# A change to a kernel

A Trainium2 kernel in Tile. Each change is traced through the code before it is run; then its result is given, and at the end why.

## The inputs

From the reference program:

~~~python
D_MODEL = 1024
BATCH = 1
SEQ = 256
DEPTH = 2
CHUNK = 64
N_META = 16
CONV_WIDTH = 31
POOL_WINDOWS = (2, 4, 8, 16)
N_POOL_GROUPS = len(POOL_WINDOWS)
POOL_GROUP = D_MODEL // N_POOL_GROUPS
D_FF = 2816
N_EXPERTS = 8
TOP_K = 2
D_FF_EXPERT = 3584
N_MIX_A = (DEPTH + 1) // 2
N_MIX_B = DEPTH // 2
N_DENSE = (DEPTH + 1) // 2
N_MOE = DEPTH // 2
RMS_EPS = 1e-6
LN_EPS = 1e-5
DEPTH_2 = 1
HEAD_DIM = 64
NSA_HEADS = 8
NSA_KV_GROUPS = 2
NSA_HPG = NSA_HEADS // NSA_KV_GROUPS
NSA_WIDTH = NSA_HEADS * HEAD_DIM
NSA_KV_WIDTH = NSA_KV_GROUPS * HEAD_DIM
CMP_LEN = 32
CMP_STRIDE = 16
CMP_HIDDEN = 2 * HEAD_DIM
SLC_BLOCK = 64
SLC_TOPN = 16
WINDOW = 512
MOBA_HEADS = 8
MOBA_WIDTH = MOBA_HEADS * HEAD_DIM
MOBA_BLOCK = 256
MOBA_TOPK = 3
TOTAL_HEADS = NSA_HEADS + MOBA_HEADS
Q_CHUNK = 32
COL_WIDTHS = (NSA_WIDTH, 6 * NSA_KV_WIDTH, 3 * NSA_HEADS, NSA_WIDTH, 3 * MOBA_WIDTH, MOBA_WIDTH, 2 * D_MODEL)
DEPTH_3 = 1
LRU_W = 256
LRU_BLOCKS = 4
LRU_BLOCK_W = LRU_W // LRU_BLOCKS
def setup_inputs(seed=0):
    out = dict(first_inputs(seed))
    for name, value in second_inputs(seed + 1).items():
        if name != "x":
            out[name + "_2"] = value
    for name, value in third_inputs(seed + 2).items():
        if name != "x":
            out[name + "_3"] = value
    return out
def setup_inputs(seed=0):
    import zlib
    import numpy as np
    out = dict(_drawn_inputs(seed))
    spreads = {}
    factors = {'cmp_pe_k_2': 8.0,
     'norm_mix_g_3': 5.151,
     'lru_ba_3': 26.22,
     'lru_bx_3': 8.0,
     'mlstm_ig_b_3': 64.0,
     'norm_ffn_g_3': 5.549,
     'final_norm_g_3': 7.673}
    for name, (base, spread) in spreads.items():
        noise = np.random.default_rng([zlib.crc32(name.encode()), seed]).standard_normal(out[name].shape)
        drawn = base * np.exp(spread * noise) if base else spread * noise
        out[name] = __import__('jax').numpy.asarray(drawn.astype(out[name].dtype))
    for name, factor in factors.items():
        out[name] = (out[name] * factor).astype(out[name].dtype)
    return out
~~~

## The kernel

This version passes the check below. Parts that the changes do not touch are left out, as marked.

~~~python
from contextlib import ExitStack
import concourse.bass as bass
import concourse.tile as tile
from concourse import mybir
F32 = mybir.dt.float32
F32R = mybir.dt.float32r
I32 = mybir.dt.int32
AF = mybir.ActivationFunctionType
OP = mybir.AluOpType
AX = mybir.AxisListType
PSUM = bass.MemoryType.PSUM
P = 128
D = 1024
KC = D // P
SEQ = 256
NMETA = 16
T0 = SEQ + NMETA
TAPS = 31
FF = 2816
NE = 8
FE = 3584
HD = 64
BIG = 1e30
def f(x):
    return x.bitcast(F32)
class Kit:
    def __init__(self, ctx, tc):
# ... lines 28 to 34 stand in the diff
        nc = self.nc
        jp = self.const.tile([P, P], F32, name="jp")
        nc.gpsimd.iota(jp, pattern=[[1, P]], base=0, channel_multiplier=-1,
                       allow_small_or_imprecise_dtypes=True)
        self.ident = self.const.tile([P, P], F32, name="ident")
        nc.vector.tensor_scalar(self.ident, jp, 0.0, None, op0=OP.is_equal)
        self.identr = self.const.tile([P, P], F32R, name="identr")
        nc.vector.tensor_copy(self.identr, self.ident)
        self.upper = self.const.tile([P, P], F32, name="upper")
        nc.vector.tensor_scalar(self.upper, jp, 0.0, None, op0=OP.is_gt)
        self.jp = jp
        self.slots = self.const.tile([P, 2 * P], F32, name="slots")
        nc.gpsimd.iota(self.slots, pattern=[[1, 2 * P]], base=0, channel_multiplier=0,
                       allow_small_or_imprecise_dtypes=True)
        self.mean_w = self.const.tile([P, P], F32, name="mean_w")
        nc.vector.memset(self.mean_w, 1.0 / D)
        self.ones = self.const.tile([P, P], F32, name="ones")
        nc.vector.memset(self.ones, 1.0)
        self.eps = self.const.tile([P, 2], F32, name="eps")
        nc.vector.memset(self.eps[:, 0:1], 1e-6)
        nc.vector.memset(self.eps[:, 1:2], 1e-5)
    def mm_tile(self, shape, name="mm"):
        self.turn = 1 - self.turn if self.wide else 0
        return self.ps.tile(shape, F32, tag=("mm", "sc")[self.turn], name=name, bufs=2)
    def sc_tile(self, shape, name="sc"):
        return self.ps.tile(shape, F32, tag="sc", name=name, bufs=2)
    def acc_tile(self, shape, name="acc"):
        return self.ps.tile(shape, F32, tag="acc", name=name, bufs=2)
    def tp_tile(self, shape, dt=F32, name="tp"):
        return self.ps.tile(shape, dt, tag="tp", name=name, bufs=2)
    def stream(self, parts, key=None, turn=False):
        raw = self.pre.pop(key, None) if key is not None else None
        return self.parts_of(self.load(parts) if raw is None else raw, turn)
    def load(self, parts):
        nc = self.nc
        if not isinstance(parts, (list, tuple)):
            parts = [parts]
        if parts[0].shape[1] == KC:
# ... lines 73 to 79 stand in the diff
                nc.sync.dma_start(raw[:, :, at:at + v.shape[2]], v)
                at += v.shape[2]
            else:
                nc.sync.dma_start(raw[:, at:at + v.shape[1], :], v)
                at += v.shape[1]
        return raw
    def parts_of(self, raw, turn=False):
        nc = self.nc
        _, a, n = raw.shape
        hi = self.hip.tile([P, a, n], F32R, tag="whi", name="whi")
        lo = self.lop.tile([P, a, n], F32R, tag="wlo", name="wlo")
        if turn:
            for y in range(2):
                r, h, l = (t[:, :, y * P:(y + 1) * P].rearrange("p a (x d) -> p a x d", x=2) if t is raw else
                           t.rearrange("p a (x y d) -> p a x y d", x=2, y=2)[:, :, :, y, :]
                           for t in (raw, hi, lo))
                nc.scalar.copy(h, r)
                nc.vector.tensor_sub(l, r, f(h))
            return hi, lo
        step = -(-a // self.pieces)
        for k in range(0, a, step):
            ks = slice(k, min(k + step, a))
            nc.scalar.copy(hi[:, ks, :], raw[:, ks, :])
            nc.vector.tensor_sub(lo[:, ks, :], raw[:, ks, :], f(hi[:, ks, :]))
        return hi, lo
    def mm3(self, out, lhi, llo, rhi, rlo, start, stop):
        mm = self.nc.tensor.matmul
        mm(out, lhi, rhi, start=start, stop=False)
        mm(out, lhi, rlo, start=False, stop=False)
        mm(out, llo, rhi, start=False, stop=stop)
    def split(self, hi, lo, src):
        self.nc.scalar.copy(hi, src)
# ... lines 112 to 117 left out
    def load_vectors(self, name, queue, groups):
# ... lines 119 to 121 left out
        at = 0
        with self.tc.tile_pool(name=name + "r", bufs=1, reuse_waits="tile") as pool:
# ... lines 124 to 126 left out
            for names, ap in groups:
                for k, n in enumerate(names):
# ... lines 129 to 150 left out
    def warm(self, func, after, square=False):
# ... lines 152 to 187 left out
        ps = self.tp_tile([P, 2, P])
        self.nc.tensor.matmul(ps, self.ones, d, start=True, stop=True)
# ... lines 190 to 199 left out
        whi, wlo = w
# ... lines 201 to 209 left out
        ps = [self.mm_tile([P, n], name=f"pr{i}") for i in range(2)]
        done = 0
        for whi, wlo in ws:
# ... lines 213 to 228 left out
        ps = [[(self.mm_tile if i else self.acc_tile)([P, 512], name=f"po{i}{h}") for h in range(2)]
              for i in range(2)]
# ... lines 231 to 244 left out
def first_dense(K, I, xT, r1):
    tc, nc = K.tc, K.nc
    with ExitStack() as s0:
        main = s0.enter_context(tc.tile_pool(name="l0", bufs=1, reuse_waits="tile"))
# ... lines 249 to 251 left out
        with ExitStack() as s1:
            inp = s1.enter_context(tc.tile_pool(name="inp", bufs=1, reuse_waits="tile"))
# ... lines 254 to 275 left out
        with tc.tile_pool(name="conv", bufs=1, reuse_waits="tile") as cv:
            conformer(K, I, cv, uhi, ulo, r)
        r = main.tile([P, T0], F32, name="r2")
        with tc.tile_pool(name="ffn0", bufs=1, reuse_waits="tile") as fp:
# ... lines 280 to 320 left out
def conformer(K, I, cv, uhi, ulo, r):
# ... lines 322 to 359 left out
    for t in range(4):
# ... lines 361 to 363 left out
        def ev_g(j, ps):
            sg = cv.tile([P, T0], F32, name="sg", bufs=2)
            nc.vector.tensor_mul(sg, ps, r)
            nc.scalar.activation(sg, sg, AF.Sigmoid, bias=K.v("b_g", 2 * t + j))
            sig[j] = sg
# ... lines 369 to 393 left out
    ps = K.mm_tile([P, T0])
# ... lines 395 to 398 left out
    for i in range(c):
        nc.vector.tensor_sub(y[:, i, :], y[:, i, :], m0)
        K.add_square(cv, ss, y[:, i, :], i, tag="sg")
# ... lines 402 to 406 left out
    K.add_square(cv, ss, y[:, c, :], c, tag="sg")
# ... lines 408 to 420 left out
def gate_up_cols(K, pool, wg_of, wu_of, uhi, ulo, r, hhi, hlo, n):
    nc = K.nc
    for t in range(FF // 256):
        wg = K.stream(wg_of(t))
        wu = K.stream(wu_of(t))
        sg = {}
        def ev_g(j, ps):
# ... lines 428 to 433 left out
            sg[j] = s
        def ev_u(j, ps):
            h = pool.tile([P, n], F32, name="hid", bufs=2)
            nc.vector.tensor_mul(h, ps, sg[j])
# ... lines 438 to 442 left out
def first_pool(K, I, xT, r):
    tc, nc = K.tc, K.nc
    with ExitStack() as s0:
        pp = s0.enter_context(tc.tile_pool(name="pool", bufs=1, reuse_waits="tile"))
        whi, wlo = K.stream(I["pool_w_group"][0].rearrange("g (k p) n -> p (g k) n", p=P))
        hi = pp.tile([P, KC, SEQ], F32R, name="plhi")
        lo = pp.tile([P, KC, SEQ], F32R, name="pllo")
        xg, cur = {}, {}
# ... lines 451 to 455 left out
        for g in (3, 2, 1, 0):
            eng = nc.gpsimd if g >= 2 else nc.vector
            for j in range(2):
                (nc.gpsimd if g == 3 else nc.vector).tensor_mul(xg[g][:, j, :], xg[g][:, j, :], r)
            w, cur[g], step = 2 << g, xg[g], 1
            while step < w:
                nxt = pp.tile([P, 2, T0], F32, name=f"pw{g}", bufs=2)
                eng.tensor_add(nxt[:, :, 2 * step - 1:], cur[g][:, :, 2 * step - 1:],
                               cur[g][:, :, step - 1:T0 - step])
                cur[g], step = nxt, 2 * step
        for g in (1, 0, 2, 3):
            cs = slice(2 * g, 2 * g + 2)
            d = pp.tile([P, 2, SEQ], F32, name="pd", bufs=2)
            nc.vector.scalar_tensor_tensor(d, cur[g][:, :, NMETA:], 0.5 / (1 << g), xg[g][:, :, NMETA:],
                                           op0=OP.mult, op1=OP.subtract)
            K.split(hi[:, cs, :], lo[:, cs, :], d)
            for j in range(2):
                c = 2 * g + j
                ps = K.mm_tile([P, SEQ])
                s = slice(j * P, (j + 1) * P)
                for k in range(2):
                    K.mm3(ps, whi[:, 2 * g + k, s], wlo[:, 2 * g + k, s], hi[:, 2 * g + k, :],
                          lo[:, 2 * g + k, :], k == 0, k == 1)
                nc.vector.scalar_tensor_tensor(xT[:, c, NMETA:], ps, K.v("pool_scale", c), xT[:, c, NMETA:],
                                               op0=OP.mult, op1=OP.add)
class Moe:
    def __init__(self, K, I, pool, h3T, row, wr, g, i8, slots):
        self.K, self.I, self.pool, self.row = K, I, pool, row
        tc, nc = K.tc, K.nc
        self.comb = pool.tile([P, 2, NE], F32, name="comb")
        self.slot = pool.tile([P, 2, NE], F32, name="slot")
        self.rms = pool.tile([P, 2], F32, name="rms")
# ... lines 488 to 494 stand in the diff
            for i in range(2):
                for c in range(KC):
                    nc.tensor.matmul(pl[:, i, :], h3T[:, c, i * P:(i + 1) * P], wr[:, c, :],
                                     start=c == 0, stop=c == KC - 1)
            L, m, oh = self.choose(tmp, pl, i8)
            sq = tmp.tile([P, 2, 2], F32, name="sq")
            for i in range(2):
                for h in range(2):
                    ns = slice(h * 512, (h + 1) * 512)
                    tp = K.tp_tile([P, 512])
                    for q in range(4):
                        nc.tensor.transpose(tp[:, q * P:(q + 1) * P],
                                            h3T[:, 4 * h + q, i * P:(i + 1) * P], K.ident)
                    nc.scalar.copy(row[:, i, ns], tp)
                    xr = tmp.tile([P, 512], F32, name="xr", bufs=2)
                    nc.gpsimd.tensor_mul(xr, row[:, i, ns], g[:, ns])
                    K.split(self.xhi[:, i, ns], self.xlo[:, i, ns], xr)
            for i in range(2):
                for h in range(2):
                    junk = tmp.tile([P, 512], F32, name="xr", bufs=2)
                    nc.scalar.activation(junk, row[:, i, h * 512:(h + 1) * 512], AF.Square,
                                         accum_out=sq[:, i, h:h + 1])
            nc.vector.tensor_add(self.rms, sq[:, :, 0], sq[:, :, 1])
            nc.scalar.activation(self.rms, self.rms, AF.Sqrt, bias=K.eps[:, 0:1], scale=1.0 / D)
            nc.vector.reciprocal(self.rms, self.rms)
            self.m, self.oh = m, oh
    def choose(self, tmp, pl, i8):
        K = self.K
        nc = K.nc
        L = tmp.tile([P, 2, NE], F32, name="L")
        nc.vector.tensor_copy(L, pl)
        m = self.pool.tile([P, 2, 2], F32, name="m")
        ix = tmp.tile([P, 2, 2], F32, name="ix")
        oh = [self.pool.tile([P, 2, NE], F32, name=f"oh{k}") for k in range(2)]
        L2 = tmp.tile([P, 2, NE], F32, name="L2")
        t = tmp.tile([P, 2, NE], F32, name="t")
        cur = L
        for k in range(2):
            nc.vector.tensor_reduce(m[:, k, :], cur, axis=AX.X, op=OP.max)
            mb = m[:, k, :][:, :, None].to_broadcast([P, 2, NE])
            nc.vector.tensor_tensor(t, cur, mb, op=OP.is_lt)
            nc.vector.scalar_tensor_tensor(t, t, float(2 * NE), i8, op0=OP.mult, op1=OP.add)
            nc.vector.tensor_reduce(ix[:, k, :], t, axis=AX.X, op=OP.min)
            nc.vector.tensor_tensor(oh[k], i8, ix[:, k, :][:, :, None].to_broadcast([P, 2, NE]),
                                    op=OP.is_equal)
            if k == 0:
                nc.vector.scalar_tensor_tensor(L2, oh[0], -3e38, L, op0=OP.mult, op1=OP.add)
                cur = L2
        M = tmp.tile([P, 2, NE], F32, name="M")
        nc.vector.tensor_add(M, oh[0], oh[1])
        pp = K.mm_tile([P, 2, NE])
        nc.tensor.matmul(pp[:, 0, :], K.upper, M[:, 0, :], start=True, stop=True)
        nc.tensor.matmul(pp[:, 1, :], K.ones, M[:, 0, :], start=True, stop=False)
        nc.tensor.matmul(pp[:, 1, :], K.upper, M[:, 1, :], start=False, stop=True)
        nc.vector.tensor_scalar(t, M, 1.0, -4.0 * SEQ, op0=OP.subtract, op1=OP.mult)
        nc.vector.tensor_add(self.slot, pp[:, 0:2, :], t)
        mx = tmp.tile([P, 1], F32, name="mx")
        pc = K.mm_tile([P, NE])
        for i in range(2):
            nc.tensor.matmul(pc, K.ones, M[:, i, :], start=i == 0, stop=i == 1)
        nc.vector.tensor_reduce(mx, pc, axis=AX.X, op=OP.max)
        nc.vector.tensor_copy(self.over, mx[0:1, :])
        return L, m, oh
    def combine(self):
        nc, tmp, m, oh = self.K.nc, self.pool, self.m, self.oh
        e = tmp.tile([P, 2, 3], F32, name="e")
        t = tmp.tile([P, 2, NE], F32, name="tc")
        nc.vector.tensor_sub(e[:, :, 0], m[:, 1, :], m[:, 0, :])
        nc.vector.tensor_mul(e[:, :, 0], e[:, :, 0], self.rms)
        nc.scalar.activation(e[:, :, 0], e[:, :, 0], AF.Exp)
        nc.vector.tensor_scalar(e[:, :, 2], e[:, :, 0], 1.0, None, op0=OP.add)
        nc.vector.reciprocal(e[:, :, 1], e[:, :, 2])
        nc.vector.tensor_mul(e[:, :, 2], e[:, :, 0], e[:, :, 1])
        nc.vector.tensor_mul(self.comb, oh[0], e[:, :, 1][:, :, None].to_broadcast([P, 2, NE]))
        nc.vector.tensor_mul(t, oh[1], e[:, :, 2][:, :, None].to_broadcast([P, 2, NE]))
        nc.vector.tensor_add(self.comb, self.comb, t)
    def pair(self, pool, e0, base):
        K = self.K
# ... lines 573 to 580 stand in the diff
                                        self.slot[:, i, e0 + j:e0 + j + 1], None, op0=OP.is_equal)
        for c0 in range(0, KC, 2):
            for src, dst, eng in ((self.xhi, gh, nc.scalar.copy), (self.xlo, gl, nc.vector.tensor_copy)):
                ps = K.tp_tile([P, 2, 2 * P])
                for c in range(2):
                    cs = slice((c0 + c) * P, (c0 + c + 1) * P)
                    for i in range(2):
                        nc.tensor.matmul(ps[:, c, :], src[:, i, cs], sel[:, i, :], start=i == 0, stop=i == 1)
                eng(dst[:, c0:c0 + 2, :], ps)
        rp = K.tp_tile([P, 2])
        rs = pool.tile([P, 2], F32, name="rs", bufs=2)
        for j in range(2):
            for i in range(2):
                nc.tensor.matmul(rp[:, j:j + 1], f(sel[:, i, j * P:(j + 1) * P]), self.rms[:, i:i + 1],
                                 start=i == 0, stop=i == 1)
        nc.vector.tensor_copy(rs, rp)
        tp = K.tp_tile([P, 2, SEQ], F32R)
        for j in range(2):
            for i in range(2):
                nc.tensor.transpose(tp[:, j, i * P:(i + 1) * P], sel[:, i, j * P:(j + 1) * P], K.identr)
        nc.vector.tensor_copy(selT, f(tp))
        return gh, gl, selT, rs
    def expert(self, pool, e, j, gathered):
        K, I = self.K, self.I
        nc = K.nc
        gh, gl, selT, rs = gathered
        r = rs[:, j:j + 1]
        js = slice(j * P, (j + 1) * P)
        WG, WU, WD = (view(I[n][0, e]) for n in ("moe_w_gate", "moe_w_up", "moe_w_down"))
        NB = FE // 512
        py = [K.acc_tile([P, 512], name=f"py{h}") for h in range(2)]
        down = None
# ... lines 613 to 623 left out
        for b in range(NB):
            bs = slice(b * 512, (b + 1) * 512)
            pgu = []
            for W in (WG, WU):
                ps = K.mm_tile([P, 512])
                for k0 in (0, 4):
                    whi, wlo = K.stream(W[:, k0:k0 + 4, bs])
                    for k in range(4):
                        K.mm3(ps, gh[:, k0 + k, js], gl[:, k0 + k, js], whi[:, k, :], wlo[:, k, :],
                              k0 + k == 0, k0 + k == KC - 1)
                pgu.append(ps)
            sg = pool.tile([P, 512], F32, name="msg", bufs=2)
            nc.scalar.activation(sg, pgu[0], AF.Silu, scale=r)
            nc.vector.scalar_tensor_tensor(sg, pgu[1], r, sg, op0=OP.mult, op1=OP.mult)
            K.pieces = 1
            if down is not None:
                run_down(down)
            tp = K.tp_tile([P, 512])
            for q in range(4):
                nc.tensor.transpose(tp[:, q * P:(q + 1) * P], sg[:, q * P:(q + 1) * P], K.ident)
            hh = pool.tile([P, 512], F32R, name="mhh", bufs=2)
            hl = pool.tile([P, 512], F32R, name="mhl", bufs=2)
            K.split(hh, hl, tp)
            down = (b, hh, hl)
        run_down(down)
        for h in range(2):
            ns = slice(h * 512, (h + 1) * 512)
            yh = pool.tile([P, 512], F32R, name="yh", bufs=1)
            yl = pool.tile([P, 512], F32R, name="yl", bufs=1)
            K.split(yh, yl, py[h])
            for i in range(2):
                ts = slice(i * P, (i + 1) * P)
                ps = K.tp_tile([P, 512])
                nc.tensor.matmul(ps, selT[:, j, ts], yh, start=True, stop=False)
                nc.tensor.matmul(ps, selT[:, j, ts], yl, start=False, stop=True)
                nc.vector.scalar_tensor_tensor(self.row[:, i, ns], ps, self.comb[:, i, e:e + 1],
                                               self.row[:, i, ns], op0=OP.mult, op1=OP.add)
    def run(self, pool, base):
        nxt = self.pair(pool, 0, base)
        if base == 0:
            self.combine()
        for e in range(NE):
            j = e % 2
            if j == 0:
                cur = nxt
            elif e + 1 < NE:
                nxt = self.pair(pool, e + 1, base)
            self.expert(pool, e, j, cur)
def router_weights(K, I, pool):
    nc = K.nc
    wr = pool.tile([P, KC, NE], F32, name="wr")
    nc.scalar.dma_start(wr, view(I["moe_w_router"][0]))
    for c in range(KC):
        nc.vector.tensor_scalar(wr[:, c, :], wr[:, c, :], K.v("ffn1", c), None, op0=OP.mult)
    i8 = pool.tile([P, 2, NE], F32, name="i8")
    nc.gpsimd.iota(i8, pattern=[[0, 2], [1, NE]], base=0, channel_multiplier=0,
                   allow_small_or_imprecise_dtypes=True)
    return wr, K.row_bcast(pool, I["ffn_norm_g"][1], "gffn"), i8
def first_moe(K, I, h3T, row, router, routed, ahead, cap=P):
    tc, nc = K.tc, K.nc
    with ExitStack() as s0:
        pool = s0.enter_context(tc.tile_pool(name="moe", bufs=1, reuse_waits="tile"))
        moe = Moe(K, I, pool, h3T, row, *router, K.slots)
        routed()
        with tc.tile_pool(name="moe_a", bufs=1, reuse_waits="tile") as work:
            moe.run(work, 0)
        ahead()
# ... lines 691 to 697 stand in the diff
def second_loads(I):
    W = view(I["w_in_2"][0])
    return [[W[:, :, 0:128], W[:, :, 256:384]], [W[:, :, 128:256], W[:, :, 384:512]],
            W[:, :, 512:768], [W[:, :, 768:896], W[:, :, 1024:1152]]]
def second_block(K, I, x, rows):
    tc, nc = K.tc, K.nc
    W = view(I["w_in_2"][0])
    sl = slopes()
    with ExitStack() as s0:
        b2 = s0.enter_context(tc.tile_pool(name="b2", bufs=1, reuse_waits="tile"))
        uhi = b2.tile([P, KC, SEQ], F32R, tag="big0", name="uhi")
        ulo = b2.tile([P, KC, SEQ], F32R, tag="big1", name="ulo")
        first = second_loads(I)
        w = K.stream(first[0], "b20", turn=True)
        K.gain_turn(uhi, ulo, x, "fpre2")
        st = {n: b2.tile([P, 2], F32, name=f"st_{n}") for n in ("r1", "r2", "s", "t")}
        g = K.rows["gfin_row"]
        for i in range(2):
            junk = b2.tile([P, D], F32, tag="y0", name="junk")
            nc.scalar.activation(junk, x[:, i, :], AF.Square, accum_out=st["r1"][:, i:i + 1])
        for i in range(2):
            nc.vector.tensor_mul(x[:, i, :], x[:, i, :], g)
            junk = b2.tile([P, D], F32, tag="y0", name="junk")
            nc.scalar.activation(junk, x[:, i, :], AF.Square, accum_out=st["r2"][:, i:i + 1])
        nc.scalar.activation(st["r1"], st["r1"], AF.Sqrt, bias=K.eps[:, 0:1], scale=1.0 / D)
        nc.vector.reciprocal(st["r1"], st["r1"])
        nc.vector.tensor_mul(st["t"], st["r1"], st["r1"])
        nc.vector.tensor_mul(st["r2"], st["r2"], st["t"])
        nc.scalar.activation(st["r2"], st["r2"], AF.Sqrt, bias=K.eps[:, 0:1], scale=1.0 / D)
        K.warm(AF.Exp, st["r2"])
        nc.vector.reciprocal(st["r2"], st["r2"])
        s = st["s"]
# ... lines 730 to 741 left out
                w = K.stream(first[1], "b21", turn=True)
            K.proj_cols(w, uhi, ulo, SEQ, lambda j, ps: nc.vector.tensor_mul(qa[:, 2 * t + j, :], ps, sb8))
        kv = b2.tile([P, 2, SEQ], F32, tag="kb", name="kv")
        K.proj_cols(K.stream(first[2], "b22", turn=True), uhi, ulo, SEQ,
                    lambda j, ps: nc.vector.tensor_mul(kv[:, j, :], ps, sb))
        kT = b2.tile([P, 2, SEQ], F32, name="kT")
        K.proj_cols(K.stream(first[3], "b23"), uhi, ulo, SEQ,
                    lambda j, ps: nc.vector.tensor_mul(kT[:, j, :], ps, sb))
        dm = b2.tile([P, 3 * P], F32, name="dm")
        nc.gpsimd.iota(dm[:, P:], pattern=[[-1, SEQ]], base=P, channel_multiplier=1,
                       allow_small_or_imprecise_dtypes=True)
        nc.gpsimd.affine_select(out=dm[:, P:], in_=dm[:, P:], pattern=[[-1, SEQ]], base=P,
                                channel_multiplier=1, compare_op=OP.is_ge, fill=BIG)
        nc.gpsimd.tensor_copy(dm[:, 0:P], dm[:, 2 * P:])
        vr = b2.tile([P, 2, 2, 2, 3 * HD], F32, tag="vr", name="vr")
        nc.gpsimd.memset(vr, 0.0)
        K.proj_rows([K.stream([W[:, :, 896:1024], W[:, :, 1152:1280]])], uhi, ulo,
                    lambda i, ps: nc.scalar.activation(
                        vr[:, i, :, :, HD:2 * HD], ps.rearrange("p (b g d) -> p b g d", b=2, g=2), AF.Copy,
                        scale=s[:, i:i + 1]))
        K.wide = False
        gates = b2.tile([P, 2, 24], F32, name="gates")
        def ev_gate(j, ps):
            gt = b2.tile([24, SEQ], F32, name="gt")
            nc.vector.tensor_mul(gt, ps[0:24], sb[0:24])
            nc.scalar.activation(gt, gt, AF.Tanh, scale=0.5)
            tp = K.tp_tile([P, 2, 24])
            for i in range(2):
                nc.tensor.transpose(tp[:, i, :], gt[:, i * P:(i + 1) * P], K.ident[0:24, 0:24])
            nc.vector.tensor_scalar(gates, tp, 1.0, 0.5, op0=OP.add, op1=OP.mult)
        K.proj_cols(K.stream(W[:, :, 1280:1304]), uhi, ulo, SEQ, ev_gate, width=24)
        kc = b2.tile([P, 2, 15], F32, name="kc")
        vblk = b2.tile([P, 8, HD], F32, name="vblk")
# ... lines 775 to 781 stand in the diff
                for c in range(4 * b + 2 * t, 4 * b + 2 * t + 2):
                    th = b2.tile([P, SEQ], F32, tag="m", name="th", bufs=2)
                    nc.scalar.activation(th, z[:, c, :], AF.Tanh, scale=0.5)
                    nc.vector.scalar_tensor_tensor(z[:, c, :], th, 1.0, z[:, c, :], op0=OP.add, op1=OP.mult)
        ya = b2.tile([P, 2, 4, SEQ], F32R, tag="y0", name="ya")
        ys = [[ya[:, 0], ya[:, 1]]]
        def out_gated(b, c, po):
            y = b2.tile([P, SEQ], F32, tag="m", name="y", bufs=2)
            nc.vector.scalar_tensor_tensor(y, po, 0.5, z[:, 4 * b + c, :], op0=OP.mult, op1=OP.mult)
            K.split(ys[b][0][:, c, :], ys[b][1][:, c, :], y)
        def nsa(c):
            po = K.acc_tile([P, SEQ], name=f"pa{c}")
            gs = slice(c // 2 * HD, c // 2 * HD + HD)
            for b in range(2):
                attend(K, b2, dm, po, [sl[4 * c], sl[4 * c + 2]],
                       lambda j: (qa[gs, 2 * c % 4 + j, :], kT[gs, b, :]),
                       lambda j, i: vr[:, i, b, c // 2, HD - j * HD:3 * HD - j * HD],
                       gates[:, :, 8 + 8 * b + 2 * c:10 + 8 * b + 2 * c], b == 0, False)
            nc.tensor.matmul(po, vblk[:, 2 * c:2 * c + 2, :], ptc, start=False, stop=True)
            return po
        po = nsa(0)
        gated(1304, 0)
        out_gated(0, 0, po)
        for c in range(1, 4):
            out_gated(0, c, nsa(c))
        qb = b2.tile([P, 4, SEQ], F32, name="qb")
        kb = b2.tile([P, 4, SEQ], F32, tag="kb", name="kb")
        for t in range(2):
            cols(1816 + 256 * t, lambda j: qb[:, 2 * t + j, :], sb8)
            cols(2328 + 256 * t, lambda j: kb[:, 2 * t + j, :], sb)
        vb = b2.tile([P, 2, 4, 3 * HD], F32, name="vb")
        nc.gpsimd.memset(vb, 0.0)
        def ev_vb(i, ps):
            pv = ps.rearrange("p (c j d) -> p c j d", c=4, j=2)
            for j in range(2):
                nc.scalar.activation(vb[:, i, :, 2 * j * HD:(2 * j + 1) * HD], pv[:, :, j, :], AF.Copy,
                                     scale=s[:, i:i + 1])
        rows_of(K, W, 2840, uhi, ulo, ev_vb)
        gated(3352, 1)
        ys.append([b2.tile([P, 4, SEQ], F32R, tag=t, name=f"yb{t}") for t in ("qa", "vr")])
        for c in range(4):
            po = K.acc_tile([P, SEQ], name=f"pb{c}")
            attend(K, b2, dm, po, [sl[4 * c + 1], sl[4 * c + 3]],
# ... lines 825 to 831 stand in the diff
                for c in range(2 * t, 2 * t + 2):
                    nc.scalar.activation(sg[b][:, c, :], sg[b][:, c, :], AF.Tanh, scale=0.5)
        mhi = b2.tile([P, KC, SEQ], F32R, tag="big0", name="mhi")
        mlo = b2.tile([P, KC, SEQ], F32R, tag="big1", name="mlo")
        for b, n in enumerate(("w_branch_a_2", "w_branch_b_2")):
            for t in range(2):
                whi, wlo = K.stream(view(I[n][0])[:, :, t * 512:(t + 1) * 512])
                for j in range(4):
                    c = 4 * t + j
                    cs = slice(j * P, (j + 1) * P)
                    ps = K.mm_tile([P, SEQ])
                    for k in range(4):
                        K.mm3(ps, whi[:, k, cs], wlo[:, k, cs], ys[b][0][:, k, :], ys[b][1][:, k, :],
                              k == 0, k == 3)
                    nc.vector.scalar_tensor_tensor(sg[b][:, c, :], sg[b][:, c, :], 1.0, ps,
                                                   op0=OP.add, op1=OP.mult)
                    if b:
                        nc.vector.tensor_add(sg[1][:, c, :], sg[0][:, c, :], sg[1][:, c, :])
                        K.split(mhi[:, c, :], mlo[:, c, :], sg[1][:, c, :])
        K.wide = True
        g = K.row_bcast(rows, I["norm_post_2"][0], "g")
        K.warm(AF.Sqrt, sg[1][:, 0, :], square=True)
        rs = b2.tile([P, 2, 3], F32, name="rso")
        r = b2.tile([P, 2, D], F32, tag="y0", name="r")
        def ev_out(i, ps):
            for h in range(2):
                junk = b2.tile([P, 512], F32, tag="s", name="junk", bufs=2)
                nc.scalar.activation(junk, ps[h], AF.Square, scale=0.5, accum_out=rs[:, i, h:h + 1])
            nc.vector.tensor_add(rs[:, i, 2:3], rs[:, i, 0:1], rs[:, i, 1:2])
            nc.scalar.activation(rs[:, i, 2:3], rs[:, i, 2:3], AF.Sqrt, bias=K.eps[:, 0:1], scale=1.0 / D)
            nc.vector.reciprocal(rs[:, i, 2:3], rs[:, i, 2:3])
            nc.vector.tensor_scalar(rs[:, i, 2:3], rs[:, i, 2:3], 0.5, None, op0=OP.mult)
            for h in range(2):
                ns = slice(h * 512, (h + 1) * 512)
                nc.vector.scalar_tensor_tensor(r[:, i, ns], ps[h], rs[:, i, 2:3], g[:, ns], op0=OP.mult, op1=OP.mult)
                nc.vector.tensor_add(x[:, i, ns], x[:, i, ns], r[:, i, ns])
        K.out_rows(view(I["w_o_2"][0]), mhi, mlo, KC, ev_out)
def rows_of(K, W, c0, uhi, ulo, evac, n=512):
    step = 2048 // n
# ... lines 871 to 877 stand in the diff
        src = I[f"cmp_w1_{n}_2"][0].rearrange("l d e -> d l e")
        for h in range(2):
            nc.scalar.dma_start(w1[h][b * HD:(b + 1) * HD], src[:, 16 * h:16 * h + 16, :])
        nc.scalar.dma_start(pe[:, b * HD:(b + 1) * HD], I[f"cmp_pe_{n}_2"][0])
        nc.scalar.dma_start(w2[:, 2 * b, :], I[f"cmp_w2_{n}_2"][0])
    nc.vector.tensor_copy(w2[:, 1, :], w2[:, 0, :])
    peT = b2.tile([P, 32], F32, name="peT")
    tp = K.tp_tile([P, 32])
    nc.tensor.transpose(tp, pe, K.ident[0:32, 0:32])
    nc.vector.tensor_copy(peT, tp)
    blk = b2.tile([P, 32, 2, 2, 16], F32, tag="y0", name="blk")
    nc.gpsimd.memset(blk, 0.0)
    for b in range(2):
        bs = slice(b * HD, (b + 1) * HD)
        for g in range(2):
            kg = kv[bs, g, :]
            src = bass.AP(tensor=kg.tensor, offset=kg.offset, ap=[list(kg.ap[0]), [1, 32], [16, 15]])
            nc.vector.tensor_tensor(blk[bs, :, b, g, 0:15], src,
                                    peT[bs, :, None].to_broadcast([HD, 32, 15]), op=OP.add)
    ph = K.mm_tile([HD, P])
    for l in range(32):
        nc.tensor.matmul(ph, blk[:, l].rearrange("p b g n -> p (b g n)"), w1[l // 16][:, l % 16, :],
                         start=l == 0, stop=l == 31)
    hc = b2.tile([HD, P], F32, name="hc")
    nc.vector.tensor_copy(hc, ph)
    th = b2.tile([HD, P], F32, name="hct")
    nc.scalar.activation(th, hc, AF.Tanh, scale=0.5)
    nc.vector.tensor_scalar(th, th, 1.0, 0.5, op0=OP.add, op1=OP.mult)
    nc.vector.tensor_mul(hc, hc, th)
    tp = K.tp_tile([P, 2, 2, 16])
    nc.tensor.transpose(tp, hc, K.ident[0:HD, 0:HD])
    hk = b2.tile([P, 2, 2, 16], F32, name="hk")
# ... lines 910 to 921 left out
    nc.gpsimd.iota(own, pattern=[[16, 2], [32, 4], [1, 16]], base=0, channel_multiplier=-1,
# ... lines 923 to 928 left out
def cmp_attention(K, b2, qa, kc, gates, pt, sl):
    nc = K.nc
    dist = b2.tile([P, 2, 15], F32, name="dist")
    nc.gpsimd.iota(dist, pattern=[[P, 2], [-16, 15]], base=-31, channel_multiplier=1,
# ... lines 933 to 964 left out
    tp = K.tp_tile([P, 2, P])
# ... lines 966 to 975 left out
        ps = K.sc_tile([P, 3 * P])
# ... lines 977 to 979 left out
    tiles = (slice(0, P), slice(P, 3 * P))
# ... lines 981 to 992 left out
        tp = K.tp_tile([P, 3 * P])
# ... lines 994 to 999 left out
def third_mix(K, I, x):
    tc, nc = K.tc, K.nc
    W = view(I["w_in_3"][0])
    with ExitStack() as s0:
        b3 = s0.enter_context(tc.tile_pool(name="b3", bufs=1, reuse_waits="tile"))
        uhi = b3.tile([P, KC, SEQ], F32R, tag="big0", name="uhi")
        ulo = b3.tile([P, KC, SEQ], F32R, tag="big1", name="ulo")
        with tc.tile_pool(name="b3n", bufs=1, reuse_waits="tile") as tmp:
# ... lines 1008 to 1011 left out
        wk = s0.enter_context(tc.tile_pool(name="b3w", bufs=1, reuse_waits="tile"))
# ... lines 1013 to 1016 left out
        for d in (slice(0, P), slice(2 * P, 3 * P)):
            nc.gpsimd.affine_select(out=causal[:, d], in_=causal[:, d], pattern=[[1, P]], base=0,
                                    channel_multiplier=-1, compare_op=OP.is_ge, fill=-BIG)
            nc.gpsimd.affine_select(out=strict[:, d], in_=strict[:, d], pattern=[[1, P]], base=0,
# ... lines 1021 to 1034 left out
        for b, n in enumerate(("mlstm_ig_b_3", "mlstm_fg_b_3")):
# ... lines 1036 to 1060 left out
        sg = {}
        for n, c0, tag in ((16, 0, "sg"), (4, 16, "q1"), (4, 20, "q0")):
            t = wk.tile([P, n, SEQ], F32, tag=tag, name=f"sg{c0}")
            for i in range(n):
                sg[c0 + i] = t[:, i, :]
        for t in range(12):
            cols(2312 + 256 * t, 256,
                 lambda j, ps: nc.scalar.activation(sg[2 * t + j], ps, AF.Sigmoid))
# ... lines 1069 to 1071 left out
        mp = s0.enter_context(tc.tile_pool(name="b3m", bufs=1, reuse_waits="tile"))
        for t in range(4):
            whi, wlo = K.stream([v[:, :, t * 256:(t + 1) * 256] for v in WB])
            for j in range(2):
# ... lines 1076 to 1078 left out
                for b in range(3):
# ... lines 1080 to 1083 left out
                    nc.vector.tensor_mul(m[min(b, 1)], ps, sg[8 * b + c])
# ... lines 1085 to 1112 left out
def stick_breaking(K, wk, strict, sqk, sv, y):
    nc = K.nc
    with K.tc.tile_pool(name="stick", bufs=1, reuse_waits="tile") as tmp:
# ... lines 1116 to 1151 left out
def mlstm(K, wk, causal, qk, gio, mv, mo, y):
    nc = K.nc
    with K.tc.tile_pool(name="mlstm", bufs=1, reuse_waits="tile") as tmp:
# ... lines 1155 to 1167 left out
        tp = K.tp_tile([P, 2, 2, 4])
        for b, n in enumerate(("a", "en")):
# ... lines 1170 to 1207 left out
def rg_lru(K, I, wk, lx, lg, y):
    nc = K.nc
    with K.tc.tile_pool(name="lru", bufs=1, reuse_waits="tile") as tmp:
        gw = tmp.tile([P, 2, 2, P], F32, name="gw")
        nc.vector.memset(gw, 0.0)
        for b, n in enumerate(("lru_wa_3", "lru_wx_3")):
# ... lines 1214 to 1225 left out
        for c in range(2):
            t = {n: tmp.tile([P, SEQ], F32, name=f"lr_{n}", bufs=1) for n in "riav"}
            for b, n in enumerate("ri"):
# ... lines 1229 to 1242 left out
def third_ffn(K, I, x, out):
    tc, nc = K.tc, K.nc
    with ExitStack() as s0:
        fp = s0.enter_context(tc.tile_pool(name="ffn3", bufs=1, reuse_waits="tile"))
        uhi = fp.tile([P, KC, SEQ], F32R, name="uhi")
        ulo = fp.tile([P, KC, SEQ], F32R, name="ulo")
        with tc.tile_pool(name="ffn3n", bufs=1, reuse_waits="tile") as tmp:
            K.row_norm_turn(tmp, uhi, ulo, x, "ffn3")
        hp = s0.enter_context(tc.tile_pool(name="ffn3h", bufs=1, reuse_waits="tile"))
        NF = FF // P
        hhi = hp.tile([P, NF, SEQ], F32R, name="hhi")
        hlo = hp.tile([P, NF, SEQ], F32R, name="hlo")
        W = view(I["w_ffn_in_3"][0])
        gate_up_cols(K, hp, lambda t: W[:, :, t * 256:(t + 1) * 256],
                     lambda t: W[:, :, FF + t * 256:FF + (t + 1) * 256], uhi, ulo, None,
                     [hhi[:, k, :] for k in range(NF)], [hlo[:, k, :] for k in range(NF)], SEQ)
        K.out_rows(view(I["w_ffn_out_3"][0]), hhi, hlo, NF, lambda i, ps: add_halves(nc, x, i, ps))
    with tc.tile_pool(name="last", bufs=1, reuse_waits="tile") as tmp:
        g = K.row_bcast(tmp, I["final_norm_g_3"], "glast")
        r = K.row_rstd(tmp, x)
        for i in range(2):
            nc.vector.scalar_tensor_tensor(x[:, i, :], x[:, i, :], r[:, i:i + 1], g,
                                           op0=OP.mult, op1=OP.mult)
            nc.sync.dma_start(out[0, i * P:(i + 1) * P, :], x[:, i, :])
def body(tc, I, out):
    nc = tc.nc
    with ExitStack() as ctx:
        K = Kit(ctx, tc)
        cols = ctx.enter_context(ExitStack())
        cp = cols.enter_context(tc.tile_pool(name="cols", bufs=1, side="right"))
        xT = cp.tile([P, KC, T0], F32, name="xT")
        r1 = cp.tile([P, T0], F32, name="r1")
        first_dense(K, I, xT, r1)
        cp = cols.enter_context(tc.tile_pool(name="cols2", bufs=1, side="right", reuse_waits="tile"))
        router = router_weights(K, I, cp)
        K.load_vectors("vec2", nc.scalar, (
            (("gfin",), I["final_norm_g"].rearrange("(o n) -> o n", o=1)), (("pre2",), I["norm_pre_2"]),
            (("mix3",), I["norm_mix_g_3"]), (("ffn3",), I["norm_ffn_g_3"]),
            (("lru_ba",), I["lru_ba_3"]), (("lru_bx",), I["lru_bx_3"]), (("lru_lam",), I["lru_lambda_3"]),
            (("lru_conv",), I["conv_lru_w_3"][0]), (("m_conv",), I["conv_mlstm_w_3"][0])))
        K.gain_product("fpre2", "gfin", "pre2")
        first_pool(K, I, xT, r1)
        rows = ctx.enter_context(tc.tile_pool(name="rows", bufs=1, reuse_waits="tile"))
# ... lines 1286 to 1292 stand in the diff
        third_mix(K, I, row)
        third_ffn(K, I, row, out)
_INS = (
    "x", "meta_tokens", "conv_w_pw1", "conv_b_pw1", "conv_w_dw", "conv_b_dw", "conv_ln_g", "conv_ln_b",
    "conv_w_pw2", "conv_b_pw2", "pool_w_group", "pool_scale", "ffn_w_gate", "ffn_w_up", "ffn_w_down",
    "moe_w_router", "moe_w_gate", "moe_w_up", "moe_w_down", "mix_norm_g", "ffn_norm_g", "final_norm_g",
    "norm_pre_2", "w_in_2", "cmp_pe_k_2", "cmp_w1_k_2", "cmp_w2_k_2", "cmp_pe_v_2", "cmp_w1_v_2",
    "cmp_w2_v_2", "w_branch_a_2", "w_branch_b_2", "w_o_2", "norm_post_2", "norm_mix_g_3", "w_in_3",
    "conv_lru_w_3", "lru_wa_3", "lru_ba_3", "lru_wx_3", "lru_bx_3", "lru_lambda_3", "conv_mlstm_w_3",
    "mlstm_ig_b_3", "mlstm_fg_b_3", "w_out_lru_3", "w_out_mlstm_3", "w_out_sb_3", "w_o_3",
    "norm_ffn_g_3", "w_ffn_in_3", "w_ffn_out_3", "final_norm_g_3",
)
def kernel(**inputs):
    import numpy as np
    import concourse.bacc as bacc
    from concourse.bass_utils import run_bass_kernel_spmd
    nc = bacc.Bacc("TRN2", target_bir_lowering=False, num_devices=1)
    arrays, I = {}, {}
    for name in _INS:
        a = np.ascontiguousarray(inputs[name])
        arrays[f"in_{name}_dram"] = a
        I[name] = nc.dram_tensor(f"in_{name}_dram", a.shape, mybir.dt.from_np(a.dtype),
                                 kind="ExternalInput").ap()
    out = nc.dram_tensor("out_0_dram", (1, SEQ, D), F32, kind="ExternalOutput").ap()
    with tile.TileContext(nc) as tc:
        body(tc, I, out)
    r = run_bass_kernel_spmd(nc, [arrays], core_ids=[0])
    return r.results[0]["out_0_dram"]
~~~

## The check

Each version is built for the chip and then run in the instruction-level simulator with its race detector on. The run must end, and the outputs must be finite and agree with the reference within bounds. A version can fail by a data race, a semaphore race, a deadlock, NaN or inf, wrong values, a read of memory that it has not written, or a refusal by the build. The simulator fills memory that was never written with NaN and refuses most reads of bytes that still belong to an earlier tile. Tile gives a tile its slot at its first write; tiles of one tag take their slots in the order in which the code first writes them, while other ready work may be reordered; a deadlock over slots is found when the kernel is built.

## Change 1, to the kernel above

~~~diff
--- before.py
+++ after.py
@@ -28,7 +28,8 @@
         self.tc, self.nc = tc, tc.nc
         self.rows, self.pre, self.pieces, self.wide, self.turn = {}, {}, 2, True, 0
         self.const = ctx.enter_context(tc.tile_pool(name="const", bufs=1, reuse_waits="tile"))
-        self.rawp = ctx.enter_context(tc.tile_pool(name="rawp", bufs=8))
+        self.raws = 8
+        self.rawp = ctx.enter_context(tc.tile_pool(name="rawp", bufs=1))
         self.hip = ctx.enter_context(tc.tile_pool(name="hip", bufs=3))
         self.lop = ctx.enter_context(tc.tile_pool(name="lop", bufs=2))
         self.ps = ctx.enter_context(tc.tile_pool(name="ps", bufs=1, space=PSUM))
@@ -73,7 +74,7 @@
             a, n = KC, sum(v.shape[2] for v in parts)
         else:
             a, n = sum(v.shape[1] for v in parts), parts[0].shape[2]
-        raw = self.rawp.tile([P, a, n], F32, tag="raw", name="raw")
+        raw = self.rawp.tile([P, a, n], F32, tag="raw", name="raw", bufs=self.raws)
         at = 0
         for v in parts:
             if parts[0].shape[1] == KC:
@@ -488,7 +489,7 @@
         self.over = pool.tile([1, 1], I32, name="over")
         self.xhi = pool.tile([P, 2, D], F32R, name="xhi")
         self.xlo = pool.tile([P, 2, D], F32R, name="xlo")
-        self.iota = slots
+        self.iota, self.depth = slots, 2
         with ExitStack() as s:
             tmp = s.enter_context(tc.tile_pool(name="route", bufs=1, reuse_waits="tile"))
             pl = K.mm_tile([P, 2, NE])
@@ -573,8 +574,8 @@
         nc = K.nc
         sel = pool.tile([P, 2, 2 * P], F32R, name="sel", bufs=1)
         selT = pool.tile([P, 2, SEQ], F32R, name="selT", bufs=2)
-        gh = pool.tile([P, KC, 2 * P], F32R, name="gh", bufs=2)
-        gl = pool.tile([P, KC, 2 * P], F32R, name="gl", bufs=2)
+        gh = pool.tile([P, KC, 2 * P], F32R, name="gh", bufs=self.depth)
+        gl = pool.tile([P, KC, 2 * P], F32R, name="gl", bufs=self.depth)
         for i in range(2):
             for j in range(2):
                 nc.vector.tensor_scalar(sel[:, i, j * P:(j + 1) * P], self.iota[:, base:base + P],
@@ -691,7 +692,9 @@
         most = nc.values_load(moe.over[0:1, 0:1], min_val=0, max_val=SEQ)
         with tc.If(most > cap):
             with tc.tile_pool(name="moe_b", bufs=1, reuse_waits="tile") as work:
+                K.rawp, rawp, K.raws, raws, moe.depth = work, K.rawp, 2, K.raws, 1
                 moe.run(work, P)
+                K.rawp, K.raws = rawp, raws
     K.pieces = 2
 def slopes():
     return [float(2.0 ** (-8.0 * i / 16)) for i in range(1, 17)]
@@ -775,7 +778,7 @@
         compress(K, I, b2, kv, kc, vblk)
         ptc = b2.tile([P, 2, P], F32, name="ptc")
         cmp_attention(K, b2, qa, kc, gates, ptc, sl)
-        z = K.rawp.tile([P, 8, SEQ], F32, tag="raw", name="z")
+        z = K.rawp.tile([P, 8, SEQ], F32, tag="raw", name="z", bufs=K.raws)
         def gated(c0, b):
             for t in range(2):
                 cols(c0 + 256 * t, lambda j: z[:, 4 * b + 2 * t + j, :], sb)
@@ -825,7 +828,7 @@
                    lambda j: (qb[j * HD:(j + 1) * HD, c, :], kb[j * HD:(j + 1) * HD, c, :]),
                    lambda j, i: vb[:, i, c, j * HD:(j + 2) * HD], None, True, True)
             out_gated(1, c, po)
-        sg = [K.rawp.tile([P, 8, SEQ], F32, tag="raw", name=f"sg{b}") for b in range(2)]
+        sg = [K.rawp.tile([P, 8, SEQ], F32, tag="raw", name=f"sg{b}", bufs=K.raws) for b in range(2)]
         for b in range(2):
             for t in range(4):
                 cols(3864 + 1024 * b + 256 * t, lambda j: sg[b][:, 2 * t + j, :], sb)
@@ -871,7 +874,7 @@
     K.proj_rows([K.stream(W[:, k:k + step, c0:c0 + n]) for k in range(0, KC, step)], uhi, ulo, evac)
 def compress(K, I, b2, kv, kc, vblk):
     nc = K.nc
-    w1 = [K.rawp.tile([P, 16, P], F32, tag="raw", name=f"w1{h}") for h in range(2)]
+    w1 = [K.rawp.tile([P, 16, P], F32, tag="raw", name=f"w1{h}", bufs=K.raws) for h in range(2)]
     pe = b2.tile([32, P], F32, name="pe")
     w2 = b2.tile([P, 3, HD], F32, name="w2")
     for b, n in enumerate("kv"):
@@ -1286,7 +1289,7 @@
         row = rows.tile([P, 2, D], F32, name="row")
         def ahead():
             K.rows["gfin_row"] = K.row_bcast(rows, I["final_norm_g"], "g")
-            for k, parts in enumerate(second_loads(I)[:0]):
+            for k, parts in enumerate(second_loads(I)):
                 K.pre[f"b2{k}"] = K.load(parts)
         first_moe(K, I, xT[:, :, NMETA:], row, router, cols.close, ahead)
         second_block(K, I, row, rows)
~~~

### Trace

1. The hunks, in order.
- `Kit.__init__`: pool `rawp` goes from `bufs=8` to `bufs=1`, with a new `self.raws = 8`.
- `Kit.load`: the `raw` tile gets `bufs=self.raws`.
- `Moe.__init__`: `self.depth = 2` is added beside `self.iota`.
- `Moe.pair`: `gh` and `gl` take `bufs=self.depth` instead of 2.
- `first_moe`, inside `tc.If(most > cap)`: `K.rawp` becomes `work`, `K.raws` becomes 2 and `moe.depth` becomes 1. The first two are restored after `moe.run(work, P)`.
- `second_block` and `compress`: tiles `z`, `sg0`, `sg1`, `w10` and `w11` get `bufs=K.raws`.
- `body`, in `ahead`: `second_loads(I)[:0]` becomes the full list, so four raw tiles are loaded early.

2. Raw ring outside the If. Does tag `raw` still have 8 slots? `load` passes `bufs=self.raws` = 8. The direct allocations `z`, `sg{b}` and `w1{h}` pass `K.raws`, restored to 8 before `second_block`. All users of tag `raw` in `rawp` agree on 8. The largest printed shapes are [P, 8, 256], [P, 4, 512] and [P, 16, 128] F32, each 8192 bytes per partition, so the ring stays at 65536 bytes. Nothing changes here.

3. Preloads. `second_loads` returns four entries. Entry 0 is two slices of [P, 8, 128], giving n = 256; entry 2 is a single AP of width 256, wrapped in a list by `load`; entries 1 and 3 match entry 0. Each has `shape[1] == KC`, so the `raw[:, :, at:...]` branch fills all 256 columns. The keys are `b20` to `b23`, and `second_block` asks for exactly `"b20"`, `"b21"`, `"b22"` and `"b23"`. The column order is that of `first[k]`, the same list. The names and bytes match.

4. Can the four held tiles starve the ring? They occupy 4 of 8 slots from `ahead()` until `parts_of` reads them in `second_block`. Between those points lies the If body, which streams many weights. Its `K.stream` calls go through `self.rawp`, now `work`, with `self.raws` = 2, so no raw tile of `rawp` is requested there. In `second_block` the `b20` to `b22` tiles are consumed in allocation order, and `b23` after them, before the later unkeyed streams. That suspicion closes on `K.rawp, rawp, K.raws, raws, moe.depth = work, K.rawp, 2, K.raws, 1`.
The right-hand side is evaluated first, so `rawp` and `raws` save the old pool and 8. The restore is correct.

5. Raw ring of 2 inside the If. `load` writes a raw tile and `parts_of` immediately reads all its pieces into `whi` and `wlo`. Does a third raw tile wait on anything later in the program than the first tile's own split? On the printed `stream` calls it does not. Its space is 2 × 8192 = 16384 bytes in `work`; removing one `gh` and one `gl` buffer (8 × 256 × 4 = 8192 bytes each) gives back 16384, so the pool does not grow from these changes.

6. Depth 1 in `pair`. With one slot, which tile is alive when the next is written? `run`, unchanged, reads:
`if j == 0: cur = nxt`
`elif e + 1 < NE: nxt = self.pair(pool, e + 1, base)`
`self.expert(pool, e, j, cur)`
First trips: before the loop, `pair(0)` writes `gh`#0 and `gl`#0. At e = 0, `cur` = #0 and `expert(0)` reads columns 0 to 127. At e = 1, j = 1, `pair(2)` is traced and writes `gh`#1 and `gl`#1; only then does `expert(1, 1, cur)` read #0, columns 128 to 255. The slot of #0 is released after all its accessors, among them `expert(1)`'s matmuls in block b = 6. So the first write of #1 waits for the end of `expert(1)`'s gate and up products. A middle trip, e = 3, repeats this with `pair(4)`. At e = 7 no pair is issued.

7. Could the scheduler simply run `expert(1)` before the copies of `pair(2)`? Other ready work may be reordered, so the wait alone is not a cycle. The shared tags decide. In `pair(2)`, for c0 = 0, `ps = K.tp_tile([P, 2, 2 * P])` is written by matmul for `gh`, and a second `tp` tile for `gl`. Tag `tp` has `bufs=2`. Their evacuations are `eng(dst[:, c0:c0 + 2, :], ps)`, the first writes of `gh`#1 and `gl`#1, which must wait. Both `tp` slots stay occupied. The tiles for c0 = 2, 4 and 6, then `rp` and the `selT` transpose tile, have not had their first write.

8. Does `expert(1)` need `tp` before it finishes reading `gh`#0? Each block b does `tp = K.tp_tile([P, 512])` and transposes `sg` into it. That tile comes later in the code than every `tp` tile of `pair(2)`, and tiles of one tag are first written in code order. It cannot get a slot until the blocked tiles pass.

9. How far can `expert(1)` go without it? `sg` has `name="msg", bufs=2`. Block 0 fills msg slot 0 and block 1 fills slot 1. Block 2's gate and up matmuls can use the PSUM slots that block 0's activation and multiply have freed: `mm` and `sc` have two buffers each, alternating while `K.wide` is true. Block 3's use those of block 1. Block 2's `sg` needs slot 0, whose reader is block 0's transpose, blocked on `tp`. So block 2's and block 3's PSUM tiles are never evacuated, and block 4's matmuls, which read `gh`#0, have no PSUM slot. Blocks 4 to 6 never run.

10. The loop of waits is then complete:
- `gh`#1 waits for `expert(1)`'s last reads of `gh`#0.
- Those wait for PSUM slots.
- The slots wait for `msg`.
- `msg` waits for block 0's transposes.
- The transposes wait for `tp`.
- `tp` waits for the copies into `gh`#1 and `gl`#1.
The omitted lines of `expert` around `run_down` could add waits but cannot remove these, since the allocations in the cycle are all printed. With depth 2, as in `moe_a`, `gh`#1 has a free slot and the chain does not form.

11. Does the runtime condition matter? The body of `tc.If(most > cap)` is scheduled as a unit whether or not the branch would be taken, and a slot deadlock is found at build. Balanced routing does not avoid it.

12. Weighing: the early loads, the ring of 2 and the restore hold up. The single-slot `gh`/`gl` against a `pair(e + 1)` issued ahead of `expert(e)` gives a slot cycle in every order that keeps the first writes of a tag in code order. It is met at build, before any value is computed. The forecast is a deadlock.

Verdict before the run: it deadlocks (chance of passing: 4 in 100).

### Result

The version deadlocked.

~~~text
DeadlockException: Deadlock detected!
Tile sel_14351 (needed by I-14355, InstTensorScalarPtr from kernel.py::581) is waiting for a slot of tag 'sel' (without tag= or offset=, a tile's tag is its name) of pool 'moe_b' (bufs=1); all of that tag's slots are held by sel_12522.
Tile gh_12524 (needed by I-12535, InstTensorCopy from kernel.py::590) is waiting for a slot of tag 'gh' (without tag= or offset=, a tile's tag is its name) of pool 'moe_b' (bufs=1); all of that tag's slots are held by gh_11575.
Tile tp_12542 (needed by I-12543, InstMatmult from kernel.py::589) is waiting for a slot of tag 'tp' (without tag= or offset=, a tile's tag is its name) of pool 'ps' (bufs=2); all of that tag's slots are held by tp_12530, tp_12536.
Tile gl_12525 (needed by I-12541, InstTensorCopy from kernel.py::590) is waiting for a slot of tag 'gl' (without tag= or offset=, a tile's tag is its name) of pool 'moe_b' (bufs=1); all of that tag's slots are held by gl_11576.
Tile wlo_12805 (needed by I-12807, InstTensorTensor from kernel.py::104) is waiting for a slot of tag 'wlo' (without tag= or offset=, a tile's tag is its name) of pool 'lop' (bufs=2); all of that tag's slots are held by wlo_12759, wlo_12777.
Tile raw_12839 (needed by I-12840, InstDMACopy from kernel.py::84) is waiting for a slot of tag 'raw' (without tag= or offset=, a tile's tag is its name) of pool 'moe_b' (bufs=2); all of that tag's slots are held by raw_12802, raw_12820.
Tile whi_12822 (needed by I-12824, InstTensorCopy from kernel.py::103) is waiting for a slot of tag 'whi' (without tag= or offset=, a tile's tag is its name) of pool 'hip' (bufs=3); all of that tag's slots are held by whi_12758, whi_12776, whi_12804.
If the tiles on a line above must be live at the same time, raise bufs= for their tag or give some of them another tag.
  line 1320, in kernel: with tile.TileContext(nc) as tc:
~~~

## Trying a fix

Steps 6 to 10 found this: gh_12524 and gl_12525, held up by gh_11575 and gl_11576, keep tp_12530 and tp_12536 occupied, so tp_12542 waits. `moe.depth` of 1 needs `pair` traced after the odd expert; restoring depth 2 would enlarge `moe_b` by 16384 bytes.

~~~diff
--- before.py
+++ after.py
@@ -668,7 +668,9 @@
             if j == 0:
                 cur = nxt
-            elif e + 1 < NE:
+            elif e + 1 < NE and self.depth > 1:
                 nxt = self.pair(pool, e + 1, base)
             self.expert(pool, e, j, cur)
+            if j == 1 and e + 1 < NE and self.depth == 1:
+                nxt = self.pair(pool, e + 1, base)
 def router_weights(K, I, pool):
     nc = K.nc
~~~

At depth 1 every `tp` tile of `expert(e)` now precedes those of `pair(e + 1)`, so the last reads of the old `gh` and `gl` need nothing from the new pair. `moe_a` keeps its order, and no tile grows. The four preloads leave four `rawp` slots, and the two-slot ring drains through earlier splits. The remaining risk is a wait in left-out lines, hidden until now; a pass is expected. Chance of passing: 84 in 100.

The patched version passed the check.

The run confirms that the build finds an order and that the check passes, not on a chip; it does not show whether the `If` branch was taken. The patch cures the fault. In `moe_b` it gives up tracing the next pair ahead of the odd expert, and no part of the change. "Steps 6 to 10 found this" is too wide: steps 9 and 10 name a middle link that the message lacks.

## Why change 1 failed

The rule, stated under "The check", is that tiles of one tag are first written in code order. Before the change a second `gh` and `gl` slot let the pair's copies run, so both `tp` slots drained before the odd expert asked for one.

The middle of the cycle differs from steps 9 and 10. While `tp` is blocked, block 0's transposes in expert(1) do not run, and its `hh` and `hl` are not made. By id count, wlo_12759 and wlo_12777 are likely the weights of `run_down(down)` for block 0, called in block 1; its stream lines are left out. Their matmuls need `hh` and `hl`, so both `wlo` slots stay held. Block 2's wlo_12805 waits, and expert(1) never reaches its last reads of the old `gh`. The `whi` and `raw` waits follow from this. `sel_12522` is held because the pair's later matmuls, which read `sel`, wait for `tp`.

Tracing the pair after the odd expert at depth 1 removes the cycle.

On a chip. The build stops while the instructions are being ordered, so no program exists and nothing reaches a chip.

The trace in hindsight. The verdict before the run was right. Steps 6 to 8 decided it, and they hold.

Step 9 puts the stop too late. It lets the products of blocks 2 and 3 run and is false in "block 4's matmuls, which read `gh`#0, have no PSUM slot" as the place where the reads stop. Blocks 0 and 1 can finish their gate and up products, and block 2 stops at its first gate stream.

Step 10 is false in "Those wait for PSUM slots" and "The slots wait for `msg`": no wait for `msg`, `mm` or `sc` is reported. The link is the `wlo` ring, likely held by `run_down`. Its stream lines are left out, so "the allocations in the cycle are all printed" is false of the reported cycle.

The early loads and the restore, examined in steps 3 and 4, are kept by the patched version, and so is the raw ring of 2 from step 5.

To carry over. When a change cuts the slots of a tag, check whether the code first writes a tile before the last reader of the tile whose slot it must take, and whether the blocked producer holds slots of another tag that this reader's path needs.
